# A change to a kernel

A Trainium2 kernel in Tile. Each change is traced through the code before it is run; then its result is given, and at the end why.

## The inputs

From the reference program:

~~~python
D_MODEL = 1024
BATCH = 1
SEQ = 1024
DEPTH = 1
DEC_BATCH = 1
DEC_SEQ = 32
PAST_LEN = 1024
CHUNK = 64
Q_BLOCK = 128
H_A = 8
D_NOPE = 64
D_ROPE = 32
D_VA = 64
D_CQ = 256
D_CKV = 256
ROPE_BASE = 10000.0
H_B = 4
D_HB = 64
W_B = H_B * 2 * D_HB
D_MIX = H_A * D_VA + W_B
D_IN = D_CQ + D_CKV + D_ROPE + 3 * W_B
D_FF = 2816
CONV_W = 3
D_PLE = 256
ALPHA = (2 * DEPTH) ** 0.25
BETA = (8 * DEPTH) ** -0.25
EPS = 1e-5
kernel_name = "hymba_mla_diffattn_convglu_stream_step"
_first_inputs = setup_inputs
_narrow_inputs = setup_inputs
~~~

The reference program's inputs, by name, type and shape:

~~~text
x_prompt: float32 [1, 1024, 1024]
x_sample: float32 [1, 32, 1024]
cache_ckv: float32 [1, 1, 1024, 256]
cache_krope: float32 [1, 1, 1024, 32]
cache_diff_k: float32 [1, 1, 1024, 4, 2, 64]
cache_diff_v: float32 [1, 1, 1024, 4, 128]
state_ffn_conv: float32 [1, 1, 2, 5632]
p_prompt: float32 [1, 1, 1024, 256]
p_sample: float32 [1, 1, 32, 256]
w_in: float32 [1, 1024, 2080]
g_cq: float32 [1, 256]
w_uq: float32 [1, 256, 768]
g_ckv: float32 [1, 256]
w_uk: float32 [1, 256, 512]
w_uv: float32 [1, 256, 512]
lambda_q1: float32 [1, 64]
lambda_k1: float32 [1, 64]
lambda_q2: float32 [1, 64]
lambda_k2: float32 [1, 64]
g_subln: float32 [1, 128]
w_o: float32 [1, 1024, 1024]
ln1_g: float32 [1, 1024]
ln1_b: float32 [1, 1024]
w_up: float32 [1, 1024, 5632]
conv_w: float32 [1, 3, 5632]
conv_b: float32 [1, 5632]
w_down: float32 [1, 2816, 1024]
ln2_g: float32 [1, 1024]
ln2_b: float32 [1, 1024]
w_ple_gate: float32 [1, 1024, 1024]
b_ple_gate: float32 [1, 1024]
w_ple_proj: float32 [1, 256, 1024]
~~~

## The kernel

This version passes the check below. Parts that the changes do not touch are left out, as marked.

~~~python
import math
from contextlib import ExitStack
import concourse.bass as bass
import concourse.tile as tile
from concourse import mybir
from concourse._compat import with_exitstack
F32 = mybir.dt.float32
F32R = mybir.dt.float32r
AF = mybir.ActivationFunctionType
ALU = mybir.AluOpType
AX = mybir.AxisListType
D = 1024
SEQ = 1024
DEC = 32
H_A = 8
H_B = 4
D_FF = 2816
NF = D_FF // 128
ALPHA = 2.0 ** 0.25
EPS = 1e-5
LAM_INIT = 0.8 - 0.6 * math.exp(-0.3 * 0)
SCALE_A = 96.0 ** -0.5
SCALE_B = 64.0 ** -0.5
BIG = 3.0e38
T = 1058
S0 = 1026
NB = ((0, 354), (354, 352), (706, 352))
TOK = [(t * 128, 128) for t in range(8)] + [(S0, DEC)]
@with_exitstack
def layer(ctx: ExitStack, tc: tile.TileContext, a, o):
    nc = tc.nc
    PE, ACT, DVE, POOL, SP = nc.tensor, nc.scalar, nc.vector, nc.gpsimd, nc.sync
    cpool = ctx.enter_context(tc.tile_pool(name="cpool", bufs=1))
    G = ctx.enter_context(tc.tile_pool(name="G", bufs=8))
    WP = ctx.enter_context(tc.tile_pool(name="WP", bufs=6))
    SL = ctx.enter_context(tc.tile_pool(name="SL", bufs=4))
    ST = ctx.enter_context(tc.tile_pool(name="ST", bufs=2))
    SM = ctx.enter_context(tc.tile_pool(name="SM", bufs=4))
    PM = ctx.enter_context(tc.tile_pool(name="PM", bufs=4, space=bass.MemoryType.PSUM))
    PD = ctx.enter_context(tc.tile_pool(name="PD", bufs=2, space=bass.MemoryType.PSUM))
    uid = [0]
    def nm(s):
        uid[0] += 1
        return f"{s}{uid[0]}"
    def gtile(shape, dt=F32R):
        return G.tile(shape, dt, tag="g", name=nm("g"))
    def pair(shape=(128, 2, T), dt=F32R):
        return WP.tile(list(shape), dt, tag="w", name=nm("w"))
    def slab(shape=(128, T), dt=F32):
        return SL.tile(list(shape), dt, tag="s", name=nm("s"))
    def stg(shape=(128, T)):
        return ST.tile(list(shape), F32, tag="t", name=nm("t"))
    def pm(shape=(128, 512)):
        return PM.tile(list(shape), F32, tag="m", name=nm("pm"))
    def pd(shape=(128, 1024)):
        return PD.tile(list(shape), F32, tag="d", name=nm("pd"))
    def small(n, dt=F32, tag=None, bufs=None):
        return SM.tile([128, n], dt, tag=tag or f"sm{n}", name=nm("sm"), bufs=bufs)
    def f(ap):
        return ap.bitcast(F32)
    def sub(eng, out, x, y):
        eng.tensor_tensor(out, x, y, ALU.subtract)
    def split(hi, lo, src, eng=None):
        ACT.copy(hi, src)
        sub(eng or DVE, lo, src, f(hi))
    gate = [None]
    def held(ins):
        if gate[0] is not None:
            tc.add_manual_dep(
                ins.ins,
                gate[0].ins.name,
                mybir.DependencyInfo(mybir.DependencyClass.NoSync, mybir.DependencyReason.DATA),
                reason="not ahead of its phase",
            )
        return ins
    def load(dst, src):
        return held(SP.dma_start(dst, src))
    def zero(ap):
        return held(POOL.memset(ap, 0.0))
    def scale(eng, out, x, s):
        return eng.tensor_scalar(out, x, s, 0.0, ALU.mult, ALU.add)
    def wload(srcs, n, eng=None):
        st = stg()
        for off, width, src in srcs:
            v = st[:, off : off + width]
            if len(src.shape) == 3:
                v = v.rearrange("p (a b) -> p a b", a=src.shape[1])
            load(v, src)
        w = pair()
        split(w[:, 0, :n], w[:, 1, :n], st[:, :n], eng)
        return w
    def three(ps, pairs):
        last = len(pairs) - 1
        for i, (sh, sl, mh, ml) in enumerate(pairs):
            PE.matmul(ps, sh, mh, start=(i == 0), stop=False)
            PE.matmul(ps, sh, ml, start=False, stop=False)
            PE.matmul(ps, sl, mh, start=False, stop=(i == last))
    def sample_rows(ps, st, wk, K, N):
        for k in range(K):
            hi, lo = wk(k)
            PE.matmul(ps[: 2 * DEC, :N], st(k), hi, start=(k == 0), stop=False)
            PE.matmul(ps[: 2 * DEC, :N], st(k), lo, start=False, stop=(k == K - 1))
    def compact(tiles, nk):
        d = small(512, F32R, tag="sam", bufs=1)[:, : nk * 64].rearrange("p (k h c) -> p k h c", k=nk, h=2)
        for i, g in enumerate(tiles):
            kk = min(2, nk - 2 * i)
            ACT.copy(d[:, 2 * i : 2 * i + kk], f(g[:, :kk, :, S0:T]))
        return d.rearrange("p k h c -> p k (h c)")
    def srow():
        return small(512, tag="srow", bufs=2)
    ident = cpool.tile([128, 128], F32, name="ident")
    SP.dma_start(ident, a["c_id"])
    neghalf = cpool.tile([128, 1], F32, name="neghalf")
    POOL.memset(neghalf, -0.5)
    def rstd(out, var, n, scale):
        v = small(n)
        w = v[: out.shape[0], :n]
        DVE.tensor_scalar(w, var, scale, EPS, ALU.mult, ALU.add)
        POOL.tensor_tensor(out, w, neghalf[: out.shape[0], 0:1].to_broadcast([out.shape[0], n]), ALU.pow)
# ... lines 120 to 123 left out
    def x_in(t):
        c0, n = TOK[t]
        st = stg()
        load(st[:n, :D], a["x_p"][c0 : c0 + n, :] if t < 8 else a["x_s"][:, :])
        for q in range(2):
            ps = pm((128, 4, 128))
            for j in range(4):
                k = 4 * q + j
                PE.transpose(ps[:, j, :n], st[:n, k * 128 : (k + 1) * 128], ident[:n, :n])
            for i in range(2):
                d = xT[2 * q + i]
                split(d[:, :, 0, c0 : c0 + n], d[:, :, 1, c0 : c0 + n], ps[:, 2 * i : 2 * i + 2, :n])
    def xs(k, hl, c0, n):
        return xT[k // 2][:, k % 2, hl, c0 : c0 + n]
    def feat_w(c):
        return wload([(0, 1024, w_in[:, :, c : c + 128])], 1024)
    def feat_block(w, dst, b):
        wv = w[:, :, :1024].rearrange("p h (k c) -> p h k c", k=8)
        c0, n = NB[b]
        ps = pm()
        three(ps[:, :n], [(wv[:, 0, k], wv[:, 1, k], xs(k, 0, c0, n), xs(k, 1, c0, n)) for k in range(8)])
        ACT.copy(dst[:, c0 : c0 + n], ps[:, :n])
# ... lines 146 to 174 left out
    def tok_tile(t, wk, N, out):
        c0, n = TOK[t]
        ps = pm()
        if t < 8:
            three(ps[:, :N], [(xs(k, 0, c0, n), xs(k, 1, c0, n), *wk(k)) for k in range(8)])
            out(ps[:, :N])
        else:
            sample_rows(ps, lambda k: xsam[:, k], wk, 8, N)
            s = srow()
            ACT.copy(s[:DEC, :N], ps[DEC : 2 * DEC, :N])
            DVE.tensor_tensor(s[:DEC, :N], ps[:DEC, :N], s[:DEC, :N], ALU.add)
            out(s[:DEC, :N])
    rows_s = cpool.tile([DEC, 1024], F32, name="rows_s", tag="x4")
# ... lines 188 to 198 left out
    def latent(t, which):
        def out_c(ps):
            n = ps.shape[0]
            junk = srow()
            ss = small(2)
            ACT.activation(junk[:n, :256], ps[:, :256], AF.Square, accum_out=ss[:n, 0:1])
            rstd(ss[:n, 1:2], ss[:n, 0:1], 1, 1.0 / 256.0)
            d = (cc[:, t] if t < 8 else cc_s)[:, which * 256 : (which + 1) * 256]
            DVE.scalar_tensor_tensor(d, ps[:, :256], ss[:n, 1:2], gbc[:n, which], ALU.mult, ALU.mult)
            if which:
                ACT.copy(kraw[:n, t], ps[:, 256:288])
                SP.dma_start(o["ckv_p"][t * 128 : (t + 1) * 128, :] if t < 8 else o["ckv_s"], d)
# ... lines 211 to 214 left out
    for t in range(9):
        tok_tile(t, lambda k: tuple(wc2[k // 3][:, hl, (k % 3) * 288 : (k % 3 + 1) * 288] for hl in (0, 1)), 288, latent(t, 1))
    kr = cpool.tile([128, 9, 32], F32, name="kr")
    x1, x2, co, si = kraw[:, :, :16], kraw[:, :, 16:], rt[:, :, :16], rt[:, :, 16:]
# ... lines 219 to 227 left out
    for t in range(9):
        tok_tile(t, lambda k: tuple(wc[k // 4][:, hl, (k % 4) * 256 : (k % 4 + 1) * 256] for hl in (0, 1)), 256, latent(t, 0))
    lam = cpool.tile([128, 1], F32, name="lam")
    lvs = stg()
# ... lines 232 to 234 left out
    ls = cpool.tile([128, 4], F32, name="ls")
# ... lines 236 to 239 left out
    DVE.tensor_tensor(lam, ls[:, 3:4], ls[:, 2:3], ALU.subtract)
    DVE.tensor_scalar(lam, lam, -LAM_INIT, None, ALU.add)
    g8 = cpool.tile([128, 128], F32, name="g8")
    load(g8, a["g_subln"].to_broadcast([128, 128]))
    scale(POOL, g8, g8, 1.0 - LAM_INIT)
    def dk_rows(t):
        c0, n = TOK[t]
        ps = pm((128, 4, 128))
        for h in range(4):
            PE.transpose(ps[:n, h], dk[:, h, c0 : c0 + n], ident)
        s = srow()
        ACT.copy(s[:n], ps[:n].rearrange("p h c -> p (h c)"))
        SP.dma_start(o["dk_p"][c0 : c0 + n, :] if t < 8 else o["dk_s"], s[:n])
    mixB = dq
    col = cpool.tile([128, 4], F32, name="col")
    load(col, a["c_col"])
    coef = cpool.tile([128, 1], F32, name="coef")
    DVE.tensor_scalar(coef, lam, col[:, 3:4], col[:, 2:3], ALU.mult, ALU.add)
    V = {}
    def sb_init():
        V["ds"] = slab()
        load(V["ds"][:, :1056], a["c_ds"])
        V["qbd"] = qbd = slab((128, 4, 2, 128), F32R)
        POOL.memset(f(qbd), 0.0)
        for h in range(4):
            for m in range(2):
                r = m * 64
                c = (h % 2) * 64 + m * 32
                split(qbd[r : r + 64, h, 0, c : c + 32], qbd[r : r + 64, h, 1, c : c + 32], dq[r : r + 64, h, S0:T])
        V["ptc"] = slab((128, 8, 128))
        V["ptl"] = cpool.tile([DEC, 128], F32, name="ptl", tag="ptl")
# ... lines 271 to 280 left out
            for j in range(4):
                PE.transpose(ps[:, j * 128 : (j + 1) * 128], st[:, j * 256 + i * 128 : j * 256 + (i + 1) * 128], ident)
            cs = slice(512 * q, 512 * q + 512)
            split(V["dkT"][i][:, 0, cs], V["dkT"][i][:, 1, cs], ps)
    def sb_scores(g):
        sb = slab()
        st = small(8, tag="bst", bufs=4)
        qbd, dkT = V["qbd"], V["dkT"]
        for b in range(3):
            c = slice(352 * b, 352 * b + 352)
            ps = pm()
            three(ps[:, :352], [(qbd[:, 2 * g + i, 0], qbd[:, 2 * g + i, 1], dkT[i][:, 0, c], dkT[i][:, 1, c]) for i in range(2)])
            DVE.scalar_tensor_tensor(sb[:, c], V["ds"][:, c], col[:, g : g + 1], ps[:, :352], ALU.mult, ALU.add)
        DVE.reduce_max(st[:, 0:1], sb[:, :1056], AX.X)
        DVE.tensor_scalar(st[:, 1:2], st[:, 0:1], -SCALE_B, None, ALU.mult)
        ACT.activation(sb[:, :1056], sb[:, :1056], AF.Exp, bias=st[:, 1:2], scale=SCALE_B, accum_out=st[:, 2:3])
        DVE.reciprocal(st[:, 3:4], st[:, 2:3])
        DVE.tensor_tensor(st[:, 4:5], st[:, 3:4], coef, ALU.mult)
        scale(POOL, sb[:, :1056], sb[:, :1056], st[:, 4:5])
        V["sb"] = sb
    def sb_turn(g):
        sb = V["sb"]
        for k in range(9):
            n = 128 if k < 8 else DEC
            pt = pm()
            PE.transpose(pt[:n, :128], sb[:, k * 128 : k * 128 + n], ident)
            v = pt[:n, :128].rearrange("p (h m q) -> p h m q", h=2, m=2)
            d = V["ptc"][:, k, g * 64 : (g + 1) * 64] if k < 8 else V["ptl"][:, g * 64 : (g + 1) * 64]
            d = d.rearrange("p (h q) -> p h q", h=2)
            ACT.copy(d, v[:, :, 0])
            DVE.tensor_tensor(d, v[:, :, 1], d, ALU.add)
    def sb_values(k0):
        if k0 == 0:
            V["po"] = pd()
        st = stg()
        load(st[:, :1024].rearrange("p (k c) -> p k c", k=2),
             a["cache_dv"].rearrange("(k p) c -> p k c", p=128)[:, k0 : k0 + 2])
        for j in range(2):
            PE.matmul(V["po"][:, :512], V["ptc"][:, k0 + j], st[:, j * 512 : (j + 1) * 512], start=(k0 + j == 0), stop=False)
    def sb_end():
        po = V["po"]
        PE.matmul(po[:, :512], V["ptl"], dv_s, start=False, stop=True)
        ob = srow()[:, :128]
        for h in range(4):
            ACT.copy(ob[h * 32 : (h + 1) * 32], po[h * 32 : (h + 1) * 32, h * 128 : (h + 1) * 128])
        junk = srow()[:, :128]
        ss = small(2)
        ACT.activation(junk, ob, AF.Square, accum_out=ss[:, 0:1])
        rstd(ss[:, 1:2], ss[:, 0:1], 1, 1.0 / 128.0)
        DVE.scalar_tensor_tensor(ob, ob, ss[:, 1:2], g8, ALU.mult, ALU.mult)
        pt = pm()
        PE.transpose(pt[:, :128], ob, ident)
        ACT.copy(mixB[:, :, S0:T], pt[:, :128].rearrange("p (h q) -> p h q", h=4))
    steps = [sb_init]
    for g in range(2):
        steps += [lambda g=g: sb_keys(g, 0), lambda g=g: sb_keys(g, 1), lambda g=g: sb_scores(g)]
        steps += [lambda t=t: dk_rows(t) for t in (range(0, 4) if g == 0 else range(4, 9))]
        steps += [lambda g=g: sb_turn(g)]
    steps += [lambda k=k: sb_values(k) for k in range(0, 8, 2)]
    dv = gtile([128, 8, 512], F32)
    for blk in range(2):
        wd = [wload([(0, 1024, w_in[:, 4 * i : 4 * i + 4, 1568 + 256 * blk : 1824 + 256 * blk])], 1024) for i in range(2)]
        for t in (8, 0, 1, 2, 3, 4, 5, 6, 7):
            def out_dv(ps, t=t):
                d = dv[:, t] if t < 8 else dv_s
                ACT.copy(d[:, 256 * blk : 256 * blk + 256], ps)
                if blk:
                    SP.dma_start(o["dv_p"][t * 128 : (t + 1) * 128, :] if t < 8 else o["dv_s"], d)
            tok_tile(t, lambda k: tuple(wd[k // 4][:, hl, (k % 4) * 256 : (k % 4 + 1) * 256] for hl in (0, 1)), 256, out_dv)
            if steps:
                steps.pop(0)()
            if blk and steps:
                steps.pop(0)()
    for s in steps:
        s()
    sb_end()
    def softmax_rows(ps, bias, n, sc, out, mx):
        DVE.tensor_tensor_reduce(out, ps, bias, -sc, BIG, ALU.add, ALU.min, mx)
    def chunks(n):
        r = [(c, min(512, n - c)) for c in range(0, n, 512)]
        return [(c, max(w, 256)) for c, w in r]
    bm, kq = {}, {}
    def prep_b(h):
        def bias():
            bm[h] = slab()
            if h == 0:
                load(bm[0][:, :1024], a["c_dist"])
            scale(POOL, bm[h][:, :1024], bm[max(h - 1, 0)][:, :1024], 0.25 if h else -2.0)
        def keys(m):
            r, q = m * 64, 64 - m * 64
            t4 = gtile([128, 4, T])
            K, Qh, Ql = t4[:, 0], t4[:, 1], t4[:, 2]
            ACT.copy(K[r : r + 64, :1024], dk[r : r + 64, h, :1024])
            scale(POOL, Qh[r : r + 64, :1024], dq[r : r + 64, h, :1024], 1.0)
            kq[h, m] = (K, Qh, Ql, t4)
        def low(m, c):
            r, q = m * 64, 64 - m * 64
            K, Qh, Ql, t4 = kq[h, m]
            cs = slice(c, c + 512)
            sub(DVE if h == 0 else POOL, Ql[r : r + 64, cs], dq[r : r + 64, h, cs], f(Qh[r : r + 64, cs]))
            sub(DVE if h == 0 else POOL, K[q : q + 64, cs], dk[r : r + 64, h, cs], f(K[r : r + 64, cs]))
            if c:
                SP.dma_start(f(t4[q : q + 64, 1:3, :1024]), f(t4[r : r + 64, 1:3, :1024]))
        return [lambda: (bias(), keys(0)), lambda: low(0, 0), lambda: low(0, 512), lambda: keys(1), lambda: low(1, 0), lambda: low(1, 512)]
    class UnitB:
        group = {}
        def __init__(self, h, i):
            self.h, self.i = h, i
        def front(self):
            h, i = self.h, self.i
            n = 128 * (i + 1)
            if i % 4 == 3:
                UnitB.group[h, i // 4] = small(16, tag="bss", bufs=3)
            ss = UnitB.group[h, i // 4]
            self.p = p2 = pair((128, 2, T), F32)
            st = small(8, tag="bst", bufs=4)
            for m in range(2):
                K, Qh, Ql, _ = kq[h, m]
                ps = pd()
                for c, w in chunks(n):
                    PE.matmul(ps[:, c : c + w], Qh[:, i * 128 : (i + 1) * 128], K[:, c : c + w], start=True, stop=False)
                    PE.matmul(ps[:, c : c + w], Ql[:, i * 128 : (i + 1) * 128], K[:, c : c + w], start=False, stop=True)
                softmax_rows(ps[:, :n], bm[h][:, 896 - 128 * i : 1024], n, SCALE_B, p2[:, m, :n], st[:, m : m + 1])
                acc = ss[:, i % 4 : i % 4 + 1] if m == 0 else st[:, 2:3]
                ACT.activation(p2[:, m, :n], p2[:, m, :n], AF.Exp, bias=st[:, m : m + 1], scale=-1.0, accum_out=acc)
            DVE.reciprocal(st[:, 3:4], st[:, 2:3])
            DVE.tensor_scalar(st[:, 4:5], ss[:, i % 4 : i % 4 + 1], st[:, 3:4], lam[:, 0:1], ALU.mult, ALU.mult)
            DVE.scalar_tensor_tensor(p2[:, 0, :n], p2[:, 1, :n], st[:, 4:5], p2[:, 0, :n], ALU.mult, ALU.add)
        def back(self):
            h, i, p2 = self.h, self.i, self.p
            ss = UnitB.group[h, i // 4]
            if i % 4 == 3:
                UnitB.po = pm((128, 4, 128))
            po = UnitB.po
            pT = slab((128, 8, 128))
            for k0 in range(0, i + 1, 4):
                kn = min(4, i + 1 - k0)
                pt = pm((128, 4, 128))
                for j in range(kn):
                    PE.transpose(pt[:, j], p2[:, 0, (k0 + j) * 128 : (k0 + j + 1) * 128], ident)
                ACT.copy(pT[:, k0 : k0 + kn], pt[:, :kn])
            ii = i % 4
            for k in range(i + 1):
                PE.matmul(po[:, ii], pT[:, k], dv[:, k, h * 128 : (h + 1) * 128], start=(k == 0), stop=(k == i))
            junk = srow()[:, :128]
            ACT.activation(junk, po[:, ii], AF.Square, accum_out=ss[:, 4 + ii : 5 + ii])
            if ii:
                return
            DVE.scalar_tensor_tensor(ss[:, 8:12], ss[:, 0:4], EPS, ss[:, 0:4], ALU.mult, ALU.mult)
            DVE.scalar_tensor_tensor(ss[:, 8:12], ss[:, 4:8], 1.0 / 128.0, ss[:, 8:12], ALU.mult, ALU.add)
            POOL.tensor_tensor(ss[:, 12:16], ss[:, 8:12], neghalf[:, 0:1].to_broadcast([128, 4]), ALU.pow)
            ob = srow()
            for q in range(4):
                DVE.scalar_tensor_tensor(ob[:, q * 128 : (q + 1) * 128], po[:, q], ss[:, 12 + q : 13 + q], g8, ALU.mult, ALU.mult)
            UnitB.out = (h, i // 4, ob)
        @staticmethod
        def finish():
            h, half, ob = UnitB.out
            UnitB.out = None
            pt = pm((128, 4, 128))
            for q in range(4):
                PE.transpose(pt[:, q], ob[:, q * 128 : (q + 1) * 128], ident)
            UnitB.last = ACT.copy(mixB[:, h, half * 512 : (half + 1) * 512], pt.rearrange("p a b -> p (a b)"))
    UnitB.out = None
    w_uq = a["w_uq"].rearrange("(k p) (h c) -> p k h c", p=128, c=96)
    w_uk = a["w_uk"].rearrange("(k p) c -> p k c", p=128)
    w_uv = a["w_uv"].rearrange("(k p) c -> p k c", p=128)
    SWAP = [(i + 16) % 32 for i in range(32)]
    L = {"vt": {}, "qrp": {}}
    def latent_in(t):
        if t == 0:
            L["cq"], L["ck"] = gtile([128, 2, 2, T]), gtile([128, 2, 2, T])
        c0, n = TOK[t]
        src = cc[:, t] if t < 8 else cc_s
        ps = pm((128, 4, 128))
        for j in range(4):
            PE.transpose(ps[:, j, :n], src[:, j * 128 : (j + 1) * 128], ident[:n, :n])
        for i, d in enumerate((L["cq"], L["ck"])):
            split(d[:, :, 0, c0 : c0 + n], d[:, :, 1, c0 : c0 + n], ps[:, 2 * i : 2 * i + 2, :n])
        if t == 8:
            for d in (L["cq"], L["ck"]):
                ACT.copy(d[:, :, :, 1024:S0], f(d[:, :, :, S0 : S0 + 2]))
    def weights_a(hf):
        h0 = 4 * hf
        L["wq"] = wload(
            [(256 * k, 256, w_uq[:, k, h0 : h0 + 4, 0:64]) for k in range(2)]
            + [(512 + 128 * k, 128, w_uq[:, k, h0 : h0 + 4, 64:96]) for k in range(2)],
            768,
        )
        L["wkv"] = wload(
            [(0, 512, w_uk[:, :, h0 * 64 : h0 * 64 + 256]), (512, 512, w_uv[:, :, h0 * 64 : h0 * 64 + 256])],
            1024,
        )
    def values(hf, t):
        if t == 0:
            L["vt"][hf] = gtile([128, 8, 4, 128])
        vt, wkv, ck = L["vt"][hf], L["wkv"], L["ck"]
        ps = pm()
        three(ps[:, :256], [(ck[:, k, 0, t * 128 : (t + 1) * 128], ck[:, k, 1, t * 128 : (t + 1) * 128],
                             wkv[:, 0, 512 + 256 * k : 768 + 256 * k], wkv[:, 1, 512 + 256 * k : 768 + 256 * k]) for k in range(2)])
        v = ps[:, :256].rearrange("p (h two c) -> p h two c", h=2, two=2)
        d = vt[:, t].rearrange("p (h two) c -> p h two c", two=2)
        for e in range(2):
            split(d[:, :, e, 64 * e : 64 * e + 64], d[:, :, e, 64 - 64 * e : 128 - 64 * e], v[:, :, e])
    def keys_init():
        L["QK"] = QK = [gtile([128, 2, 2, T]) for _ in range(2)]
        L["krs"] = krs = cpool.tile([128, DEC], F32R, name="krs")
        kps = pd()
        for t in range(8):
            PE.transpose(kps[:32, t * 128 : (t + 1) * 128], kr[:, t], ident)
        for e in range(2):
            split(QK[e][64:96, 1, 0, :1024], QK[e][64:96, 1, 1, :1024], kps[:32, :1024])
        kps = pm()
        PE.transpose(kps[:32, :DEC], kr[:DEC, 8], ident[:DEC, :DEC])
        ACT.copy(krs[0:32], kps[:32, :DEC])
        ACT.copy(krs[32:64], kps[:32, :DEC])
        sub(DVE, krs[64:96], kps[:32, :DEC], f(krs[0:32]))
        L["mixA"] = gtile([128, 4, T], F32)
        L["mask"] = slab()
        load(L["mask"][:, :1024], a["c_mask"])
        L["qsn"] = cpool.tile([128, 4, 64], F32, name="qs_nope", tag="y1")
        POOL.memset(L["qsn"], 0.0)
        L["qsr"] = cpool.tile([128, 2, 128], F32R, name="qs_rope", tag="y2")
    def rotary(hf):
        wq, cq = L["wq"], L["cq"]
        qrp = L["qrp"][hf] = pair()
        for c0, n in NB:
            tab = stg()
            load(tab[:, : 2 * n].rearrange("p (a c) -> p a c", a=2), a["c_rq"].rearrange("a p c -> p a c")[:, :, c0 : c0 + n])
            ps = pm()
            three(ps[:, :n], [(wq[:, 0, 512 + 128 * k : 640 + 128 * k], wq[:, 1, 512 + 128 * k : 640 + 128 * k],
                               cq[:, k, 0, c0 : c0 + n], cq[:, k, 1, c0 : c0 + n]) for k in range(2)])
            x, y = srow()[:, :n], srow()[:, :n]
            ACT.copy(y, ps[:, :n])
            DVE.tensor_tensor(x, ps[:, :n], tab[:, :n], ALU.mult)
            DVE.stream_shuffle(y, y, SWAP)
            POOL.tensor_tensor(y, y, tab[:, n : 2 * n], ALU.mult)
            DVE.tensor_tensor(x, x, y, ALU.add)
            split(qrp[:, 0, c0 : c0 + n], qrp[:, 1, c0 : c0 + n], x)
        for j in range(4):
            r = slice(32 * j, 32 * j + 32)
            for part, rows in ((0, 0), (1, 32), (0, 64)):
                ACT.copy(L["qsr"][rows : rows + 32, hf, 32 * j : 32 * j + 32], f(qrp[r, part, S0:T]))
    KB = ((0, 512), (512, 512))
    def prep_a(pr, park):
# ... lines 526 to 533 left out
        for which in range(2):
            cT = L["ck"] if which else L["cq"]
            ww = L["wkv"] if which else L["wq"]
            for c0, n in KB if which else NB:
                ps = pm()
                three(ps[:, :n], [(ww[:, 0, 256 * k + 128 * pp : 256 * k + 128 * pp + 128],
                                   ww[:, 1, 256 * k + 128 * pp : 256 * k + 128 * pp + 128],
                                   cT[:, k, 0, c0 : c0 + n], cT[:, k, 1, c0 : c0 + n]) for k in range(2)])
                cs = slice(c0, c0 + n)
                split(QK[0][0:64, which, 0, cs], QK[0][0:64, which, 1, cs], ps[0:64, :n])
                if park:
                    ACT.copy(L["park"][64 * which : 64 * which + 64, cs], ps[64:128, :n])
                else:
                    split(QK[1][0:64, which, 0, cs], QK[1][0:64, which, 1, cs], ps[64:128, :n])
                if c0 + n == T:
                    for e in range(2):
                        r = slice(64 * e, 64 * e + 64)
                        ACT.copy(L["qsn"][r, pr, 32 * e : 32 * e + 32], ps[r, S0 - c0 : T - c0])
    def unpark(pr):
        hf, j = pr // 2, 2 * (pr % 2) + 1
        d, src = L["QK"][1], L["park"]
        SP.dma_start(f(d[64:96, 0]), f(L["qrp"][hf][32 * j : 32 * j + 32]))
        for which in range(2):
            s = src[64 * which : 64 * which + 64, :1024]
            h, l = d[0:64, which, 0, :1024], d[0:64, which, 1, :1024]
            scale(POOL, h, s, 1.0)
            if which:
                DVE.tensor_tensor(l, s, f(h), ALU.subtract)
            else:
                sub(POOL, l, s, f(h))
    class UnitA:
        pts = {}
        def __init__(self, h, i):
            self.h, self.i = h, i
        def front(self):
            h, i = self.h, self.i
            n = 128 * (i + 1)
            qk = L["QK"][h % 2]
            Q, K = qk[:96, 0], qk[:96, 1]
            self.p = p = slab() if i % 3 else stg()
            st = small(4, tag="ast", bufs=4)
            ps = pd()
            for c, w in chunks(n):
                three(ps[:, c : c + w], [(Q[:, 0, i * 128 : (i + 1) * 128], Q[:, 1, i * 128 : (i + 1) * 128],
                                          K[:, 0, c : c + w], K[:, 1, c : c + w])])
            softmax_rows(ps[:, :n], L["mask"][:, 896 - 128 * i : 1024], n, SCALE_A, p[:, :n], st[:, 0:1])
            ACT.activation(p[:, :n], p[:, :n], AF.Exp, bias=st[:, 0:1], scale=-1.0, accum_out=st[:, 1:2])
            DVE.reciprocal(st[:, 2:3], st[:, 1:2])
            UnitA.last = scale(POOL, p[:, :n], p[:, :n], st[:, 2:3])
        def back(self):
            h, i, p = self.h, self.i, self.p
            vt = L["vt"][h // 4]
            j, ib = divmod(i, 2)
            kt = 2 * (j + 1)
            if ib:
                UnitA.pts = [pair((128, 2, 4, 256)) for _ in range((kt + 3) // 4)]
            pts = UnitA.pts
            if i in (7, 3):
                UnitA.po = pm()
            po = UnitA.po
            for k0 in range(0, i + 1, 4):
                kn = min(4, i + 1 - k0)
                pt = pm((128, 4, 128))
                for jj in range(kn):
                    PE.transpose(pt[:, jj], p[:, (k0 + jj) * 128 : (k0 + jj + 1) * 128], ident)
                d = pts[k0 // 4]
                split(d[:, 0, :kn, 128 * ib : 128 * ib + 128], d[:, 1, :kn, 128 * ib : 128 * ib + 128], pt[:, :kn])
            if ib:
                POOL.memset(f(pts[-1][:, :, (kt - 1) % 4, 0:128]), 0.0)
                return
            c = 256 * (j % 2)
            for k in range(kt):
                for hl in range(2):
                    PE.matmul(po[:, c : c + 256], vt[:, k, h % 4], pts[k // 4][:, hl, k % 4],
                              start=(k == 0 and hl == 0), stop=(k == kt - 1 and hl == 1))
            if j % 2 == 0:
                e = h % 2
                own, oth = slice(64 * e, 64 * e + 64), slice(64 - 64 * e, 128 - 64 * e)
                d = L["mixA"][own, h // 2, 256 * j : 256 * j + 512]
                ACT.copy(d, po[oth])
                DVE.tensor_tensor(d, po[own], d, ALU.add)
        finish = staticmethod(lambda: None)
    def sa_query():
        x = pair((128, 2, T), F32)
        L["wukT"] = wukT = x[:, 0, :1024].rearrange("p (a b) -> p a b", a=4)
        st = stg()
        load(st[:, :1024].rearrange("p (k c) -> p k c", k=2), w_uk)
        for k in range(2):
            ps = pm((128, 4, 128))
            for pr in range(4):
                PE.transpose(ps[:, pr], st[:, k * 512 + pr * 128 : k * 512 + pr * 128 + 128], ident)
            ACT.copy(wukT[:, :, k * 128 : (k + 1) * 128], ps)
        L["qab"] = qab = pair((128, 2, 2, 256))
        for k in range(2):
            ps = pm()
            for pr in range(4):
                PE.matmul(ps[:, pr * 64 : pr * 64 + 64], wukT[:, pr, k * 128 : (k + 1) * 128], L["qsn"][:, pr], start=True, stop=True)
            split(qab[:, k, 0], qab[:, k, 1], ps[:, :256])
    def sa_load():
        L["cth"] = gtile([128, 2, 2, T])
        g = gtile([128, 2, 2, T], F32)
        L["call"] = g[:, 0].rearrange("p a b -> p (a b)")[:, :2048].rearrange("p (k c) -> p k c", k=8)
        L["pta"] = g[:, 1].rearrange("p a b -> p (a b)")[:, :2048].rearrange("p (k c) -> p k c", k=8)
        load(L["call"], a["cache_ckv"].rearrange("(k p) c -> p k c", p=128))
    def sa_keys(k):
        cth, call = L["cth"], L["call"]
        for q in range(2):
            ps = pm()
            for j in range(4):
                PE.transpose(ps[:, j * 128 : (j + 1) * 128], call[:, 4 * q + j, k * 128 : (k + 1) * 128], ident)
            split(cth[:, k, 0, 512 * q : 512 * q + 512], cth[:, k, 1, 512 * q : 512 * q + 512], ps)
        ACT.copy(cth[:, k, :, 1024:1056], f(L["ck"][:, k, :, S0:T]))
    def sa_rotary():
        crs = stg()[:, :256].rearrange("p (k c) -> p k c", k=8)
        load(crs, a["cache_kr"].rearrange("(k p) c -> p k c", p=128))
        krc = L["krc"] = pair()[:, 0]
        kps = pd()
        for t in range(8):
            PE.transpose(kps[:32, t * 128 : (t + 1) * 128], crs[:, t], ident)
        ACT.copy(krc[0:32, :1024], kps[:32])
        ACT.copy(krc[32:64, :1024], kps[:32])
        sub(DVE, krc[64:96, :1024], kps[:32], f(krc[0:32, :1024]))
        ACT.copy(krc[:96, 1024:1056], f(L["krs"][:96]))
        L["ptal"] = cpool.tile([DEC, 256], F32, name="ptal", tag="ptl")
    def sa_scores(g):
        sb = L["sb", g] = slab()
        st = small(8, tag="bst", bufs=4)
        gs = slice(128 * g, 128 * g + 128)
        qab, cth, krc = L["qab"], L["cth"], L["krc"]
        for b in range(3):
            c = slice(352 * b, 352 * b + 352)
            ps = pm()
            PE.matmul(ps[:, :352], L["qsr"][:96, g], krc[:96, c], start=True, stop=False)
            for k in range(2):
                PE.matmul(ps[:, :352], qab[:, k, 0, gs], cth[:, k, 0, c], start=False, stop=False)
                PE.matmul(ps[:, :352], qab[:, k, 0, gs], cth[:, k, 1, c], start=False, stop=False)
                PE.matmul(ps[:, :352], qab[:, k, 1, gs], cth[:, k, 0, c], start=False, stop=(k == 1))
            ACT.copy(sb[:, c], ps[:, :352])
        DVE.reduce_max(st[:, 0:1], sb[:, :1056], AX.X)
        DVE.tensor_scalar(st[:, 1:2], st[:, 0:1], -SCALE_A, None, ALU.mult)
        ACT.activation(sb[:, :1056], sb[:, :1056], AF.Exp, bias=st[:, 1:2], scale=SCALE_A, accum_out=st[:, 2:3])
        DVE.reciprocal(st[:, 3:4], st[:, 2:3])
        scale(POOL, sb[:, :1056], sb[:, :1056], st[:, 3:4])
    def sa_turn(g):
        sb = L["sb", g]
        gs = slice(128 * g, 128 * g + 128)
        for k0 in range(0, 8, 4):
            pt = pm((128, 4, 128))
            for j in range(4):
                PE.transpose(pt[:, j], sb[:, (k0 + j) * 128 : (k0 + j + 1) * 128], ident)
            ACT.copy(L["pta"][:, k0 : k0 + 4, gs], pt)
        pt = pm()
        PE.transpose(pt[:DEC, :128], sb[:, 1024:1056], ident)
        ACT.copy(L["ptal"][:, gs], pt[:DEC, :128])
    def sa_values(k):
        if k == 0:
            L["ola"] = srow()
        ps = pm()
        for j in range(8):
            PE.matmul(ps[:, :256], L["call"][:, j, k * 128 : (k + 1) * 128], L["pta"][:, j], start=(j == 0), stop=False)
        PE.matmul(ps[:, :256], cc_s[:, 256 + k * 128 : 384 + k * 128], L["ptal"], start=False, stop=True)
        ACT.copy(L["ola"][:, k * 256 : (k + 1) * 256], ps[:, :256])
    def sa_end():
        wv = stg()
        load(wv[:, :1024].rearrange("p (k c) -> p k c", k=2), w_uv)
        ola = L["ola"]
        ps = pm()
        for pr in range(4):
            for k in range(2):
                PE.matmul(ps[:, pr * 64 : pr * 64 + 64], wv[:, k * 512 + pr * 128 : k * 512 + pr * 128 + 128],
                          ola[:, k * 256 + pr * 64 : k * 256 + pr * 64 + 64], start=(k == 0), stop=(k == 1))
        v = ps[:, :256].rearrange("p (pr e q) -> p pr e q", pr=4, e=2)
        for e in range(2):
            ACT.copy(L["mixA"][64 * e : 64 * e + 64, :, S0:T], v[64 * e : 64 * e + 64, :, e])
    units = [UnitB(h, i) for h in range(4) for i in range(7, -1, -1)]
    units += [UnitA(h, i) for h in range(8) for i in range(7, -1, -1)]
    hooks = {}
    def hook(n, *fs):
        hooks.setdefault(n, []).extend(fs)
    def open_gate():
        gate[0] = UnitB.last
    for h in range(3):
        for k, st in enumerate(prep_b(h + 1)):
            hook(8 * h + 1 + k, st)
    for t in range(9):
        hook(24 + t // 2, lambda t=t: latent_in(t))
    hook(24, open_gate, lambda: weights_a(0))
    hook(27, keys_init)
    hook(28, lambda: rotary(0))
    hook(30, lambda: prep_a(0, False))
    for t in range(8):
        hook(31, lambda t=t: values(0, t))
    for pr in range(1, 4):
        base = 32 + 16 * pr
        if pr == 2:
            hook(base - 14, lambda: weights_a(1))
            for t in range(8):
                hook(base - 12 + t // 2, lambda t=t: values(1, t))
            hook(base - 8, lambda: rotary(1))
        hook(base - 5, lambda pr=pr: prep_a(pr, True))
        hook(base + 3, lambda pr=pr: unpark(pr))
    for n, s in enumerate((sa_load, sa_query, lambda: sa_keys(0), lambda: sa_keys(1), sa_rotary, lambda: sa_scores(0),
                           lambda: sa_scores(1), lambda: sa_turn(0), lambda: sa_turn(1), lambda: sa_values(0), lambda: sa_values(1), sa_end)):
        hook(84 + n, s)
    for st in prep_b(0):
        st()
    LAG = 3
    for n in range(len(units) + LAG):
        for s in hooks.get(n, ()):
            s()
        if n < len(units):
            units[n].front()
        if n >= LAG:
            if UnitB.out:
                UnitB.finish()
            units[n - LAG].back()
    mixA = L["mixA"]
    gate[0] = UnitA.last
    acc = [gtile([128, 4, 1024], F32) for _ in range(2)]
    acc_s = cpool.tile([DEC, 1024], F32, name="acc_s", tag="x4")
    def arow(t):
        return acc[t // 4][:, t % 4] if t < 8 else acc_s
    hT = [gtile([128, 2, 2, T]) for _ in range(4)]
    order = (8, 7, 6, 5, 4, 3, 2, 1, 0)
    def mix_in(t):
        c0, n = TOK[t]
        for i in range(4):
            src = (mixA if i < 2 else mixB)[:, 2 * (i % 2) : 2 * (i % 2) + 2, c0 : c0 + n]
            split(hT[i][:, :, 0, c0 : c0 + n], hT[i][:, :, 1, c0 : c0 + n], src)
    mix_in(8)
    msam = compact(hT, 8)
    w_o = a["w_o"].rearrange("(k p) c -> p k c", p=128)
    lng = slab()
    lnb = slab()
    load(lng[:, :D], a["ln1_g"].to_broadcast([128, D]))
    load(lnb[:, :D], a["ln1_b"].to_broadcast([128, D]))
    def hs(k, hl, c0, n):
        return hT[k // 2][:, k % 2, hl, c0 : c0 + n]
    def proj_rows(t, wk, N, K=8, st=hs):
        c0, n = TOK[t]
        ps = pm()
        if t < 8:
            three(ps[:, :N], [(st(k, 0, c0, n), st(k, 1, c0, n), *wk(k)) for k in range(K)])
            return ps[:, :N], None
        sample_rows(ps, lambda k: msam[:, k], wk, K, N)
        return ps[:DEC, :N], ps[DEC : 2 * DEC, :N]
    def wo_block(c, N):
        return [wload([(0, 1024, w_o[:, i * (1024 // N) : (i + 1) * (1024 // N), c : c + N])], 1024) for i in range(8 * N // 1024)]
    def wo_at(ws, N):
        per = 1024 // N
        return lambda k: tuple(ws[k // per][:, hl, (k % per) * N : (k % per + 1) * N] for hl in (0, 1))
    def residual(t, c, N, ps, ps2, x):
        n = TOK[t][1]
        d = arow(t)[:n, c : c + N]
        DVE.scalar_tensor_tensor(d, x, ALPHA, ps, ALU.mult, ALU.add)
        if ps2 is not None:
            lo = small(512, tag="srow", bufs=2)
            ACT.copy(lo[:n, :N], ps2)
            DVE.tensor_tensor(d, d, lo[:n, :N], ALU.add)
    def xload(t, c, N):
        n = TOK[t][1]
        st = stg()
        load(st[:n, :N], a["x_p"][t * 128 : (t + 1) * 128, c : c + N] if t < 8 else a["x_s"][:, c : c + N])
        return st[:n, :N]
    def norm(r, n, g, b):
        bs = small(12, tag="bn")
        mv = small(4, tag="mv")
        for i in range(2):
            DVE.bn_stats(bs[:n, 6 * i : 6 * i + 6], r[:, 512 * i : 512 * i + 512])
        DVE.bn_aggr(mv[:n, 0:2], bs[:n].rearrange("p (a b) -> p a b", a=2))
        rstd(mv[:n, 2:3], mv[:n, 1:2], 1, 1.0)
        DVE.tensor_scalar(r, r, mv[:n, 0:1], mv[:n, 2:3], ALU.subtract, ALU.mult)
        POOL.tensor_tensor(r, r, g[:n, :D], ALU.mult)
        POOL.tensor_tensor(r, r, b[:n, :D], ALU.add)
    wb = [wo_block(256 * i, 256) for i in range(2)]
    mix_in(order[1])
    for i in range(2):
        wb.append(wo_block(256 * (i + 2), 256))
        for m, t in enumerate(order):
            x = xload(t, 256 * i, 256)
            if i == 0 and 1 < m + 1 < 9:
                mix_in(order[m + 1])
            ps, ps2 = proj_rows(t, wo_at(wb[i], 256), 256)
            residual(t, 256 * i, 256, ps, ps2, x)
    def h_rows(t):
        x = xload(t, 512, 512)
        for i in (2, 3):
            ps, ps2 = proj_rows(t, wo_at(wb[i], 256), 256)
            residual(t, 256 * i, 256, ps, ps2, x[:, 256 * (i - 2) : 256 * (i - 1)])
        norm(arow(t)[: TOK[t][1]], TOK[t][1], lng, lnb)
    def h_cols(t):
        c0, n = TOK[t]
        r = arow(t)[:n]
        ps = pd((128, 8, 128))
        for j in range(8):
            PE.transpose(ps[:, j, :n], r[:, j * 128 : (j + 1) * 128], ident[:n, :n])
        for i in range(4):
            d = hT[i]
            split(d[:, :, 0, c0 : c0 + n], d[:, :, 1, c0 : c0 + n], ps[:, 2 * i : 2 * i + 2, :n])
        scale(POOL, r, r, ALPHA)
    NM = 2 * NF
    cp = cpool.tile([128, 6, NM], F32, name="cp", tag="y1")
# ... lines 836 to 843 left out
    ucol = cpool.tile([128, 4, NM], F32, name="ucol", tag="y2")
    w_up = a["w_up"].rearrange("(k p) c -> p k c", p=128)
    w_dn = a["w_down"].rearrange("(k p) c -> p k c", p=128)
    def up_w(m):
        return wload([(0, 1024, w_up[:, :, m * 128 : (m + 1) * 128])], 1024)
    def up_block(w, U, b):
        wv_ = w[:, :, :1024].rearrange("p h (k c) -> p h k c", k=8)
        c0, n = NB[b]
        ps = pm()
        three(ps[:, :n], [(wv_[:, 0, k], wv_[:, 1, k], hs(k, 0, c0, n), hs(k, 1, c0, n)) for k in range(8)])
        ACT.copy(U[:, 2 + c0 : 2 + c0 + n], ps[:, :n])
    def up_slab():
        U = slab((128, T + 2))
        held(POOL.memset(U[:, 0:2], 0.0))
        return U
    def conv(m, U):
        ACT.copy(U[:, S0 : S0 + 2], cp[:, 4:6, m])
        POOL.tensor_copy(ucol[:, 0:2, m], U[:, 1024:1026])
        POOL.tensor_copy(ucol[:, 2:4, m], U[:, T : T + 2])
        z = slab()
        DVE.tensor_scalar(z, U[:, 0:T], cp[:, 0, m : m + 1], cp[:, 3, m : m + 1], ALU.mult, ALU.add)
        for j in (1, 2):
            DVE.scalar_tensor_tensor(z, U[:, j : j + T], cp[:, j, m : m + 1], z, ALU.mult, ALU.add)
        return z
    def up(m):
        w = up_w(m)
        U = up_slab()
        for b in (2, 1, 0):
            up_block(w, U, b)
        return conv(m, U)
    groups = [list(range(i, min(i + 4, NF))) for i in range(0, NF, 4)]
    acts = {}
    UnitF = [None]
    def glu(fi, zg=None):
        zg = up(fi) if zg is None else zg
        ACT.activation(zg, zg, AF.Gelu)
        zv = up(NF + fi)
        UnitF[0] = DVE.tensor_tensor(zg, zg, zv, ALU.mult)
        return zg
    def keep(fi, zg):
        if fi % 2 == 0:
            acts[fi // 2] = gtile([128, 2, 2, T])
        d = acts[fi // 2][:, fi % 2]
        split(d[:, 0], d[:, 1], zg)
    def down_rows(t, fs, ws, c, asam):
        c0, n = TOK[t]
        ps = pm()
        at = lambda i: acts[fs[i] // 2][:, fs[i] % 2]
        wk = lambda i: (ws[i][:, 0, c : c + 512], ws[i][:, 1, c : c + 512])
        if t < 8:
            three(ps, [(at(i)[:, 0, c0 : c0 + n], at(i)[:, 1, c0 : c0 + n], *wk(i)) for i in range(len(fs))])
        else:
            sample_rows(ps, lambda i: asam[:, i], wk, len(fs), 512)
        d = arow(t)[:n, c : c + 512]
        DVE.tensor_tensor(d, ps[:n], d, ALU.add)
        if t == 8:
            lo = small(512, tag="srow", bufs=2)
            ACT.copy(lo[:n], ps[n : 2 * n])
            DVE.tensor_tensor(d, d, lo[:n], ALU.add)
    def wdown(fs):
        return [wload([(0, 1024, w_dn[:, fi])], 1024) for fi in fs]
    NLAG = 2
    for m in range(9):
# ... lines 907 to 917 left out
    up_block(w0, U0, 0)
    gate[0] = None
    keep(0, glu(0, conv(0, U0)))
    for fi in groups[0][1:]:
        keep(fi, glu(fi))
    def down(fs, ws):
        asam = compact([acts[fi // 2] for fi in fs[::2]], len(fs))
        for t in order:
            for c in (0, 512):
                down_rows(t, fs, ws, c, asam)
    for gi, fs in enumerate(groups[:-2]):
        nxt = groups[gi + 1]
        ws = wdown(fs)
        z = glu(nxt[0])
        down(fs, ws)
        keep(nxt[0], z)
        for fi in nxt[1:]:
# ... lines 935 to 948 left out
    for j in range(4):
        PE.transpose(ps[:NM, j * 128 : (j + 1) * 128], ucol[:, j], ident)
    urow = small(512, tag="srow", bufs=2)
    ACT.copy(urow[:NM], ps[:NM])
    for j in range(4):
        d = o["conv_p"] if j < 2 else o["conv_s"]
        SP.dma_start(d[j % 2].rearrange("(m p) -> m p", p=128), urow[:NM, j * 128 : (j + 1) * 128])
    fs = groups[-1]
    ws = wdown(fs)
    asam = compact([acts[fi // 2] for fi in fs[::2]], len(fs))
    tabs = gtile([128, 4, T], F32)
    for i, key in enumerate(("ln2_g", "ln2_b", "b_gate")):
# ... lines 961 to 964 left out
    def p_in(t):
        c0, n = TOK[t]
        st = stg()
        load(st[:n, :256], a["p_p"][t * 128 : (t + 1) * 128, :] if t < 8 else a["p_s"])
        ps = pm((128, 4, 128))
        for k in range(2):
            PE.transpose(ps[:, k, :n], st[:n, k * 128 : (k + 1) * 128], ident[:n, :n])
        for k in range(2):
            split(pT[k][:, 0, c0 : c0 + n], pT[k][:, 1, c0 : c0 + n], ps[:, k, :n])
    h2 = {}
    def y_norm(t):
        for c in (0, 512):
            down_rows(t, fs, ws, c, asam)
        norm(arow(t)[: TOK[t][1]], TOK[t][1], tabs[:, 0], tabs[:, 1])
    def y_cols(t):
        n = TOK[t][1]
        r = arow(t)[:n]
        h2[t] = [slab((128, 8, 128), F32R) for _ in range(2)]
        ps = pd((128, 8, 128))
        for j in range(8):
            PE.transpose(ps[:, j, :n], r[:, j * 128 : (j + 1) * 128], ident[:n, :n])
        split(h2[t][0][:, :, :n], h2[t][1][:, :, :n], ps[:, :, :n])
# ... lines 987 to 1010 left out
_NAMES = {
# ... lines 1012 to 1024 left out
_OUTS = [
# ... lines 1026 to 1033 left out
def _constants():
    import numpy as np
    f32 = np.float32
    half = 16
    inv = (f32(1.0) / (f32(10000.0) ** (np.arange(half, dtype=f32) / f32(half)))).astype(f32)
    pos = np.arange(1056, dtype=f32)
    ang = (pos[:, None] * inv[None, :]).astype(f32)
    cos, sin = np.cos(ang).astype(f32), np.sin(ang).astype(f32)
    c = {"c_id": np.eye(128, dtype=f32)}
# ... lines 1043 to 1047 left out
    rq[0][:, :, :, cols] = cos.T
    rq[1][:, 0, :, cols] = -sin[:, None, :]
    rq[1][:, 1, :, cols] = sin[:, None, :]
    c["c_rq"] = rq.reshape(2, 128, T)
    p = np.arange(128)[:, None]
    s = np.arange(1024)[None, :] - 896
    barred = (s // 64) > (p // 64)
    c["c_dist"] = np.where(barred, f32(1e30), np.abs(p - s)).astype(f32)
    c["c_mask"] = np.where(barred, f32(-1e30), f32(0.0)).astype(f32)
    q = (np.arange(128) % 32)[:, None]
    c["c_ds"] = np.abs(1024 + q - np.arange(1056)[None, :]).astype(f32)
    r = np.arange(128)
    col = np.zeros((128, 4), f32)
# ... lines 1061 to 1066 left out
def kernel(**inputs):
# ... lines 1068 to 1076 left out
    for k, v in data.items():
        arrays[f"in_{k}"] = v
        a[k] = nc.dram_tensor(f"in_{k}", v.shape, _mybir.dt.from_np(v.dtype), kind="ExternalInput").ap()
    for k, s, _ in _OUTS:
        o[k] = nc.dram_tensor(f"out_{k}", s, F32, kind="ExternalOutput").ap()
# ... lines 1082 to 1086 left out
~~~

## The check

Each version is built for the chip and then run in the instruction-level simulator with its race detector on. The run must end, and the outputs must be finite and agree with the reference within bounds. A version can fail by a data race, a semaphore race, a deadlock, NaN or inf, wrong values, a read of memory that it has not written, or a refusal by the build. The simulator fills memory that was never written with NaN and refuses most reads of bytes that still belong to an earlier tile. Tile gives a tile its slot at its first write; tiles of one tag take their slots in the order in which the code first writes them, while other ready work may be reordered; a deadlock over slots is found when the kernel is built.

## Change 1, to the kernel above

~~~diff
--- before.py
+++ after.py
@@ -359,6 +359,9 @@
     def chunks(n):
         r = [(c, min(512, n - c)) for c in range(0, n, 512)]
         return [(c, max(w, 256)) for c, w in r]
+    hooks = {}
+    def hook(n, *fs):
+        hooks.setdefault(n, []).extend(fs)
     bm, kq = {}, {}
     def prep_b(h):
         def bias():
@@ -429,19 +432,16 @@
             DVE.scalar_tensor_tensor(ss[:, 8:12], ss[:, 0:4], EPS, ss[:, 0:4], ALU.mult, ALU.mult)
             DVE.scalar_tensor_tensor(ss[:, 8:12], ss[:, 4:8], 1.0 / 128.0, ss[:, 8:12], ALU.mult, ALU.add)
             POOL.tensor_tensor(ss[:, 12:16], ss[:, 8:12], neghalf[:, 0:1].to_broadcast([128, 4]), ALU.pow)
-            ob = srow()
+            ob = small(512, tag="sam", bufs=1)
             for q in range(4):
                 DVE.scalar_tensor_tensor(ob[:, q * 128 : (q + 1) * 128], po[:, q], ss[:, 12 + q : 13 + q], g8, ALU.mult, ALU.mult)
-            UnitB.out = (h, i // 4, ob)
-        @staticmethod
-        def finish():
-            h, half, ob = UnitB.out
-            UnitB.out = None
+            hook(UnitB.step + 3, lambda: self.finish(ob))
+        def finish(self, ob):
+            h, half = self.h, self.i // 4
             pt = pm((128, 4, 128))
             for q in range(4):
                 PE.transpose(pt[:, q], ob[:, q * 128 : (q + 1) * 128], ident)
             UnitB.last = ACT.copy(mixB[:, h, half * 512 : (half + 1) * 512], pt.rearrange("p a b -> p (a b)"))
-    UnitB.out = None
     w_uq = a["w_uq"].rearrange("(k p) (h c) -> p k h c", p=128, c=96)
     w_uk = a["w_uk"].rearrange("(k p) c -> p k c", p=128)
     w_uv = a["w_uv"].rearrange("(k p) c -> p k c", p=128)
@@ -612,7 +612,6 @@
                 d = L["mixA"][own, h // 2, 256 * j : 256 * j + 512]
                 ACT.copy(d, po[oth])
                 DVE.tensor_tensor(d, po[own], d, ALU.add)
-        finish = staticmethod(lambda: None)
     def sa_query():
         x = pair((128, 2, T), F32)
         L["wukT"] = wukT = x[:, 0, :1024].rearrange("p (a b) -> p a b", a=4)
@@ -707,9 +706,6 @@
             ACT.copy(L["mixA"][64 * e : 64 * e + 64, :, S0:T], v[64 * e : 64 * e + 64, :, e])
     units = [UnitB(h, i) for h in range(4) for i in range(7, -1, -1)]
     units += [UnitA(h, i) for h in range(8) for i in range(7, -1, -1)]
-    hooks = {}
-    def hook(n, *fs):
-        hooks.setdefault(n, []).extend(fs)
     def open_gate():
         gate[0] = UnitB.last
     for h in range(3):
@@ -739,13 +735,12 @@
         st()
     LAG = 3
     for n in range(len(units) + LAG):
+        UnitB.step = n
         for s in hooks.get(n, ()):
             s()
         if n < len(units):
             units[n].front()
         if n >= LAG:
-            if UnitB.out:
-                UnitB.finish()
             units[n - LAG].back()
     mixA = L["mixA"]
     gate[0] = UnitA.last
~~~

### Trace

1. The diff, hunk by hunk.
 - `hooks` and `hook` move up, ahead of `prep_b`.
 - In `UnitB.back`, `ob` changes from `srow()` (tag `srow`, 2 slots) to `small(512, tag="sam", bufs=1)`. The handover in `UnitB.out` becomes `hook(UnitB.step + 3, lambda: self.finish(ob))`, and `finish` becomes an instance method. It still takes one `pm` bank and writes `mixB`.
 - `UnitA.finish` is dropped.
 - The old definition of `hooks` is removed.
 - The main loop sets `UnitB.step = n` and no longer calls `finish`.

2. Names. `hook` is defined before `class UnitB`, so `back` finds it as a closure of `layer`. The old `hooks = {}` is gone, so nothing empties the dictionary later. `UnitB.step` is set at the head of each trip, before any `back`. The lambda catches `self` and the local `ob`, both belonging to one call of `back` and not rebound. No printed line still reads `UnitB.out` or calls `UnitA.finish`.

3. When does each `finish` run? `units` holds (h, 7..0) at index 8h + 7 - i. `back` runs at index + 3. The `if ii: return` lets only i = 4 and i = 0 through, at steps 8h+6 and 8h+10. Their hooks are at 8h+9 and 8h+13.
 - h = 0: `ob` written at 6 and 10, finished at 9 and 13.
 - h = 2: written at 22 and 26, finished at 25 and 29.
 - h = 3: written at 30 and 34, finished at 33 and 37.
 The loop goes to n = 98, so every hook is reached. An entry is added three keys ahead, never to the list being iterated. All eight halves of `mixB` are written.

4. Can one slot carry `ob`? The write at step 10 comes after the finish hook at step 9. The write at 14 (h = 1, i = 4) follows the finish at 13. The pattern is write 8h+6, read 8h+9, write 8h+10, read 8h+13, write 8h+14. The last transpose of each tile is always traced before the next tile's first write, hooks running before `back` within a trip. So at most one `ob` is live, and its release never depends on an instruction that is behind the next `ob`. A delay of 4 would have put the read at step 10, where the hook still precedes `back`; 3 leaves a whole trip.

5. Other holders of `sam`. `compact` makes the tag with `small(512, F32R, tag="sam", bufs=1)`: 512 x 4 = 2048 bytes per partition, the same as 512 F32, so the slot does not grow. `xsam` is read in `tok_tile` by `sample_rows(ps, lambda k: xsam[:, k], ...)`; the last printed such call is t = 8 in `blk` = 1 of the `dv` loop. That is before the unit loop and before the first `ob` at step 6. The allocation of `xsam` itself is in left-out lines, but its tile, if of this tag, has no printed reader later than that. Next comes `msam = compact(hT, 8)`, after the loop; the last `ob` is read at step 37. `tok_tile` is not called in any printed hook. Both neighbours close.

6. Contents of `ob`. Four `scalar_tensor_tensor` writes cover columns 0 to 511 on 128 partitions, with q from 0 to 3, before the transposes read q * 128 to q * 128 + 128. Everything read is written. `ob` is SBUF F32 and `ident` is F32, the same types as with `srow`. The output `pt` is one 2 KiB bank.

7. PSUM slots. `finish` now allocates `pt` at 8h+9 and 8h+13. `UnitB.po` is allocated at 8h+3 (i = 7) and 8h+7 (i = 3), and last read at 8h+6 and 8h+10. So at 8h+9 the `po` of the second half is live while `pt` is taken. Does this starve the four `m` slots? `po` holds one; `pt` needs only `ob`, whose producers read the former `po` and are complete in code order, and it is released by one `ACT.copy`. Three slots rotate among short-lived tiles. At 8h+13 = 8(h+1)+5 the `po` of the next head is live, the same count. At step 37 `UnitA.po` (from step 35) is live and `UnitB.po` ended at 34. No wait points forward in code.

8. Does the later write to `mixB` = `dq` hit a reader of queries, or a read of old data? `finish` for head h writes `dq[:, h, ...]` for columns 0 to 1023, at 8h+9 or later. Readers of these columns of `dq[:, h]` are `keys` and `low` of `prep_b(h)`, hooked at 8(h-1)+1 to 8(h-1)+6, or before the loop for h = 0. For h = 3 that is 17 to 22, against writes at 33 and 37. The sample columns S0:T are untouched. `mixB` is first read by `mix_in` after the loop. The order holds.

9. The gate. `open_gate` sits at step 24 and reads `UnitB.last`. Before, the latest `finish` then was the one at step 23 (h = 2, half 1). Now the finish at 25 has not run; the latest is step 21, for h = 1, half 0. So `UnitB.last` exists, and no attribute error arises. The gate is two trips looser: loads of `weights_a` may be scheduled earlier. Does an early load overtake something whose bytes it needs? Its `stg` slot is still granted in code order of tag `t`, and its data come from inputs. The gate's edge is `NoSync`, so correctness never rested on it. The edge runs from a later-traced load to an earlier-traced copy, as the data dependences do, so with them it forms no cycle.

10. The `srow` ring. Dropping `ob` leaves `junk` alone there in `UnitB.back`. `rotary` at step 28 takes `x` and `y`, two slots, both released inside its own code. `ob` no longer stays across a trip in this ring, so pressure falls.

11. Forecast. The riskiest new access is the single `sam` slot held for three trips; it closes through `hook(UnitB.step + 3, ...)` landing one trip before the next `back` with ii = 0, and through `for s in hooks.get(n, ())` running ahead of `back`. The looser gate is second and affects only timing. No fault was found, so a pass is expected.

Verdict before the run: it passes the check (chance of passing: 91 in 100).

### Result

The version passed the check.

## Why change 1 passed

A near version deadlocked:

~~~text
DeadlockException: Deadlock detected!
Tile t534_3609 (needed by I-3610, InstDMACopy from kernel.py::77) is waiting for a slot of tag 't' of pool 'ST' (bufs=2); all of that tag's slots are held by t526_3573, t530_3591.
Tile sm528_3582 (needed by I-3585, InstTensorTensor from kernel.py::515) is waiting for a slot of tag 'srow' of pool 'SM' (bufs=2); all of that tag's slots are held by sm506_3468, sm529_3583.
Tile pm544_3656 (needed by I-3657, InstMatmult from kernel.py::423) is waiting for a slot of tag 'm' of pool 'PM' (bufs=4); all of that tag's slots are held by pm519_3537, pm527_3575, pm531_3593, pm535_3611.
[cut]
~~~

From that version to this one:

~~~diff
--- before.py
+++ after.py
@@ -433,5 +433,5 @@
             DVE.scalar_tensor_tensor(ss[:, 8:12], ss[:, 4:8], 1.0 / 128.0, ss[:, 8:12], ALU.mult, ALU.add)
             POOL.tensor_tensor(ss[:, 12:16], ss[:, 8:12], neghalf[:, 0:1].to_broadcast([128, 4]), ALU.pow)
-            ob = srow()
+            ob = small(512, tag="sam", bufs=1)
             for q in range(4):
                 DVE.scalar_tensor_tensor(ob[:, q * 128 : (q + 1) * 128], po[:, q], ss[:, 12 + q : 13 + q], g8, ALU.mult, ALU.mult)
~~~

The delicate place is the time `ob` now waits. It is written at step 26 and read by `finish` at step 29, and in between `rotary(0)` at step 28 takes `x, y = srow(), srow()` from the two `srow` slots. `ob = small(512, tag="sam", bufs=1)` keeps `ob` out of that ring. Its own single slot is safe: each `finish` is traced before the next `ob` is written, and `msam` comes after the loop.

The near version kept `ob = srow()`. Its message shows an `InstTensorTensor` waiting for `sm528_3582`, with the two slots held by `sm506_3468` and `sm529_3583`. These are likely `x`, the old `ob` and `y`, since `y` is written before `x`. `ob` is freed only by `finish`, whose `pt` comes later in tag `m`. That tag is full: `pm527_3575`, `pm531_3593` and `pm535_3611` are likely the three `rotary` blocks, with `pm519_3537` likely `UnitB.po`. So `x` waits for `ob`, and `ob` waits for a bank behind the blocks that need `x`. The rule, first writes of one tag in code order, comes from the check's text. The original kernel also used `srow`, but it finished one step later, at step 27, before `rotary`.

On a chip. No chip run of this version is shown, and a pass in the simulator leaves that open.

The trace in hindsight. The forecast was right. Step 10 decided it: it found that `rotary` needs both `srow` slots and that `ob` has left that ring. Steps 3 and 4 gave the write and read order that makes one `sam` slot enough. Step 11 ranked the `sam` slot as riskiest, while the near run shows the `srow` ring was the tighter place. Step 5 rested partly on the left-out allocation of `xsam`; the pass settles for the build and the simulator that its slot is free in time. The pass also settles there the bank count of step 7 and the looser gate of step 9.

To carry over. When a change delays the last reader of a tile, list every allocation of its tag traced between the write and the new read; if one helper there needs all the slots at once and the delayed read in turn waits behind that helper, as through tag `m` here, one cure is to keep the delayed tile out of that tag, for example in a tag that is idle meanwhile, as `sam` is here, whose single slot must be read out before its next write.
